# A change to a kernel

A Trainium2 kernel in raw Bass. Each change is traced through the code before it is run; then its result is given, and at the end why.

## The inputs

From the reference program:

~~~python
D_MODEL = 1024
BATCH = 1
SEQ = 1024
DEPTH = 1
DEC_BATCH = 8
DEC_SEQ = 1
PAST_LEN = 8192
PAGE_SIZE = 128
H_RET = 8
DK_RET = 64
DV_RET = 64
RET_WIDTH = H_RET * DV_RET
RET_CHUNK = 128
RET_ROPE_BASE = 10000.0
H_ATT = 8
HD_ATT = 64
ATT_WIDTH = H_ATT * HD_ATT
ATT_ROPE_THETA = 500000.0
ROT_DIMS = HD_ATT // 4
DILATIONS = ((128, 1), (512, 4), (2048, 16))
WINDOW_MAX = 2048
Q_BLOCK = 128
MIX_WIDTH = RET_WIDTH + ATT_WIDTH
PROJ_WIDTH = 4 * RET_WIDTH + 3 * ATT_WIDTH
PROJ_SPLITS = (RET_WIDTH, 2 * RET_WIDTH, 3 * RET_WIDTH, 4 * RET_WIDTH,
               4 * RET_WIDTH + ATT_WIDTH, 4 * RET_WIDTH + 2 * ATT_WIDTH)
D_FF = 2816
CONV_W = 3
PLE_DIM = 256
LN_EPS = 1e-5
ALPHA = (2 * DEPTH) ** 0.25
BETA = (8 * DEPTH) ** -0.25
kernel_name = "hymba_retnet_dilated_convffn_step"
_drawn_inputs = setup_inputs
def setup_inputs(seed: int = 0) -> dict:
    key = jax.random.key(seed)
    ks = jax.random.split(key, 22)
    f32 = jnp.float32
    win_buf = min(WINDOW_MAX, PAST_LEN)
    two_f = 2 * D_FF
    def nrm(k, shape, scale):
        return jax.random.normal(k, shape, f32) * scale
    return {
        'x_prompt': nrm(ks[0], (BATCH, SEQ, D_MODEL), 1.0),
        'x_sample': nrm(ks[1], (DEC_BATCH, DEC_SEQ, D_MODEL), 1.0),
        'cache_k_win': nrm(ks[2], (DEPTH, DEC_BATCH, win_buf, H_ATT, HD_ATT), 1.0),
        'cache_v_win': nrm(ks[3], (DEPTH, DEC_BATCH, win_buf, H_ATT, HD_ATT), 1.0),
        'state_ret': nrm(ks[4], (DEPTH, DEC_BATCH, H_RET, DK_RET, DV_RET), 0.5),
        'state_conv': nrm(ks[5], (DEPTH, DEC_BATCH, CONV_W - 1, two_f), 1.0),
        'p_prompt': nrm(ks[6], (DEPTH, BATCH, SEQ, PLE_DIM), 1.0),
        'p_sample': nrm(ks[7], (DEPTH, DEC_BATCH, DEC_SEQ, PLE_DIM), 1.0),
        'ln_in_g': 1.0 + nrm(ks[8], (D_MODEL,), 0.02),
        'ln_in_b': nrm(ks[9], (D_MODEL,), 0.02),
        'w_in': nrm(ks[10], (DEPTH, D_MODEL, PROJ_WIDTH), D_MODEL ** -0.5),
        'w_out': nrm(ks[11], (DEPTH, MIX_WIDTH, D_MODEL), BETA * MIX_WIDTH ** -0.5),
        'ln1_g': 1.0 + nrm(ks[12], (DEPTH, D_MODEL), 0.02),
        'ln1_b': nrm(ks[13], (DEPTH, D_MODEL), 0.02),
        'w_up': nrm(ks[14], (DEPTH, D_MODEL, two_f), D_MODEL ** -0.5),
        'conv_w': nrm(ks[15], (DEPTH, CONV_W, two_f), CONV_W ** -0.5),
        'conv_b': nrm(ks[16], (DEPTH, two_f), 0.02),
        'w_down': nrm(ks[17], (DEPTH, D_FF, D_MODEL), BETA * D_FF ** -0.5),
        'w_ple_gate': nrm(ks[18], (DEPTH, D_MODEL, D_MODEL), D_MODEL ** -0.5),
        'w_ple_proj': nrm(ks[19], (DEPTH, PLE_DIM, D_MODEL), BETA * PLE_DIM ** -0.5),
        'ln2_g': 1.0 + nrm(ks[20], (DEPTH, D_MODEL), 0.02),
        'ln2_b': nrm(ks[21], (DEPTH, D_MODEL), 0.02),
    }
def setup_inputs(seed=0):
    import zlib
    import numpy as np
    out = dict(_drawn_inputs(seed))
    spreads = {}
    factors = {'ln1_g': 2.824, 'ln1_b': 2.692, 'conv_b': 6.469, 'ln2_g': 2.943, 'ln2_b': 2.748}
    for name, (base, spread) in spreads.items():
        noise = np.random.default_rng([zlib.crc32(name.encode()), seed]).standard_normal(out[name].shape)
        drawn = base * np.exp(spread * noise) if base else spread * noise
        out[name] = __import__('jax').numpy.asarray(drawn.astype(out[name].dtype))
    for name, factor in factors.items():
        out[name] = (out[name] * factor).astype(out[name].dtype)
    return out
~~~

## The kernel

This version passes the check below. Parts that the changes do not touch are left out, as marked.

~~~python
from contextlib import ExitStack
import numpy as np
import concourse.bass as bass
from concourse import mybir
F32 = mybir.dt.float32
F16 = mybir.dt.float16
ALU = mybir.AluOpType
ACT = mybir.ActivationFunctionType
AX_X = mybir.AxisListType.X
ds = bass.ds
P = 128
D = 1024
SEQ = 1024
NB = 8
NT = SEQ // P
KD = D // P
H = 8
E = 64
# ... lines 19 to 22 left out
D_FF = 2816
NCH = D_FF // P
# ... lines 25 to 27 left out
S_ACT = 16.0
S_W = 64.0
UNSCALE = 1.0 / (S_ACT * S_W)
ATT_SCALE = E ** -0.5
NEG = -1e30
BASE = 4
PASSES = ((0, 0), (0, 1), (1, 0))
def build(nc, x_prompt, x_sample, cache_k, cache_v, state_ret, state_conv, p_prompt, p_sample,
# ... lines 36 to 40 left out
    with outer:
# ... lines 42 to 44 left out
        own, before = [], []
        def sems(names):
            made = [nc.alloc_semaphore(name=f"{stage[0]}_{n}") for n in names.split()]
            own.extend(made)
            return made
# ... lines 50 to 77 left out
        PS = outer.enter_context(nc.psum_tensor("PS", [P, 8, 512], F32))
        HRES = sb(outer, "HRES", [P, NT + 1, D])
        HT = sb(outer, "HT", [P, 2, KD, SEQ + NB], F16)
# ... lines 81 to 87 left out
        CW = sb(outer, "CW", [P, 4, 2 * NCH])
        CWS = sb(outer, "CWS", [P, 3, 2 * NCH])
# ... lines 90 to 93 left out
        NU = 2 * 2 * 7 * 4 * P
        FLAT = WS[:].rearrange("p a b k n -> p (a b k n)")
        UW = FLAT[:, 0:NU].rearrange("p (u a s k n) -> p u a s k n", u=2, a=2, s=7, k=4)
        SDOWN = FLAT[:, NU:].bitcast(F32)
        SPARE = FLAT[:, NU // 2:NU // 2 + 8192].bitcast(F32).rearrange("p (h s n) -> p h s n", h=2, s=4)
# ... lines 99 to 109 left out
        with ExitStack() as st:
# ... lines 111 to 120 left out
            CRAW = sb(st, "CRAW", [P, 4, P])
            SRAW = sb(st, "SRAW", [P, 2 * NB, P])
# ... lines 123 to 126 left out
            def rows(i):
                return P if order[i] < NT else NB
            with nc.Block() as block:
# ... lines 130 to 222 left out
                    def deviation(i):
                        u, n = i % 2, rows(i)
                        pool.wait_ge(var_ready, BASE + i + 1)
                        nc.gpsimd.tensor_tensor(RSTD[:n, u:u + 1], VE[:n, u:u + 1], EPSC[:n, 0:1], ALU.pow).then_inc(rstd_ready, 1)
# ... lines 227 to 237 left out
                def _(pe):
                    count_from_base(pe, 3)
                    pe.wait_ge(const_in, BASE + 32)
                    for i, t in enumerate(order):
# ... lines 242 to 245 left out
                        for k in range(KD):
                            last = nc.tensor.transpose(PS[:, 2 * u + k // 4, (k % 4) * P:(k % 4) * P + n],
                                                       HRES[:n, t, k * P:(k + 1) * P], IDENT[:n, :n])
                        last.then_inc(turned, 1)
                        if i == NT // 2 + 1:
                            pe.wait_ge(par_in, BASE + 48)
                            for j in range(4 + 2 * NB):
                                src = CRAW[:2 * NCH, j] if j < 4 else SRAW[:2 * NCH, j - 4]
# ... lines 254 to 292 left out
        with ExitStack() as st:
# ... lines 294 to 311 left out
            TB, SB, RB = PS[:, 2, 0:256], PS[:, 3:5, 0:P], PS[:, 6, 0:P]
# ... lines 313 to 566 left out
        with ExitStack() as st:
# ... lines 568 to 581 left out
            MX = sb(st, "MX", [P, 4])
            SUM = sb(st, "SUM", [P, 4])
            RCP = sb(st, "RCP", [P, 4])
            Z, OB, TB = PS[:, 0:2], PS[:, 6], PS[:, 7, 0:2 * P].rearrange("p (j n) -> p j n", j=2)
# ... lines 586 to 617 left out
            with nc.Block() as block:
# ... lines 619 to 794 left out
                def _(act):
                    count_from_base(act, 4)
                    def exponential(x):
                        w = (x // 2 % NT + 1) * P
                        act.wait_ge(masked, BASE + x + 1)
                        nc.scalar.activation(PR[:, x % 4, 0:w], PR[:, x % 4, 0:w], ACT.Exp, scale=-1.0,
                                             bias=MX[:, x % 4:x % 4 + 1], accum_out=SUM[:, x % 4:x % 4 + 1]).then_inc(exp_ready, 1)
# ... lines 802 to 818 left out
                    def split(g):
                        for n, p, c in split_of(g):
# ... lines 821 to 827 left out
                            dst, src = weights(p, c)
# ... lines 829 to 868 left out
                def _(dve):
# ... lines 870 to 885 left out
                    def low(x):
# ... lines 887 to 911 left out
                    def split(g):
                        for n, p, c in split_of(g):
                            dve.wait_ge(whi, BASE + n + 1)
                            dst, src = weights(p, c)
# ... lines 916 to 939 left out
        with ExitStack() as st:
# ... lines 941 to 963 left out
            MX = sb(st, "MX", [P, 2])
            SUM = sb(st, "SUM", [P, 2])
# ... lines 966 to 975 left out
            def mix_parts(odd, j):
                r = slice(odd * E, (odd + 1) * E)
                src = MPS[r, j * R8:(j + 1) * R8].rearrange("p (b k t) -> p t k b", b=NB, t=2)[:, odd]
# ... lines 979 to 984 left out
            MPS = PS[:, 4, 0:2 * R8]
# ... lines 986 to 988 left out
            def cached(src, b, pat):
                step = (1, 4, 16)[pat]
                return src[0, b, WIN - P * step:WIN].rearrange("(i d) h e -> i d (h e)", d=step)[:, 0]
            with nc.Block() as block:
# ... lines 993 to 1032 left out
                def _(pool):
# ... lines 1034 to 1041 left out
                    whole = [P, E // 2, E]
# ... lines 1043 to 1057 left out
                def _(dve):
# ... lines 1059 to 1120 left out
                    for odd in range(2):
                        for j in range(2):
                            src, dst = mix_parts(odd, j)
                            nc.vector.scalar_tensor_tensor(dst[:, :, 1], src, S_ACT, dst[:, :, 0], ALU.mult, ALU.subtract)
                @block.scalar
                def _(act):
# ... lines 1127 to 1137 left out
                    for odd in range(2):
                        for j in range(2):
                            src, dst = mix_parts(odd, j)
# ... lines 1141 to 1199 left out
        SLOTS = 6
        with ExitStack() as st:
# ... lines 1202 to 1205 left out
            PP = sb(st, "PP", [P, D])
# ... lines 1207 to 1211 left out
            VE = sb(st, "VE", [P, 2])
            RSTD = sb(st, "RSTD", [P, 2])
# ... lines 1214 to 1224 stand in the diff
            chunks = [w_ple_gate[0, k * P:(k + 1) * P] for k in range(KD)] + [w_ple_proj[0, k * P:(k + 1) * P] for k in range(PLE // P)]
            NW = len(chunks)
# ... lines 1227 to 1232 stand in the diff
            def th(a, t):
                return TH[:, a, :, :, ds((t - HALF) * P, P)].rearrange("p s k n -> p (s k) n")
            def rows(t):
                return P if t < NT else NB
            with nc.Block() as block:
                @block.sync
                def _(sp):
                    count_from_base(sp, 0)
                    def load_p(t):
                        if t >= 2:
                            sp.wait_ge(p_turned, BASE + t - 1)
                        src = p_prompt[0, 0, t * P:(t + 1) * P] if t < NT else p_sample[0, :, 0]
# ... lines 1245 to 1262 left out
                def _(pe):
                    count_from_base(pe, 3)
                    def turn(t):
                        n = rows(t)
# ... lines 1267 to 1275 stand in the diff
                        mm.then_inc(turned, 1)
                    def turn_p(t):
                        n = rows(t)
# ... lines 1279 to 1346 left out
                def _(act):
# ... lines 1348 to 1356 left out
                    def high_p(t):
# ... lines 1358 to 1361 left out
                        nc.scalar.activation(PT[:, t % 2, 0, :, 0:n], PB.rearrange("p (k n) -> p k n", k=2)[:, :, :n], ACT.Copy,
                                             scale=S_ACT).then_inc(phi, 1)
                    def sigmoid(t):
                        n = rows(t)
# ... lines 1366 to 1368 left out
                        src = GB if t < NT else TB
                        nc.scalar.activation(R[:n], src[:n].rearrange("p b n -> p (b n)"), ACT.Sigmoid, scale=UNSCALE).then_inc(sig_ready, 1)
# ... lines 1371 to 1380 stand in the diff
                    for c in range(KD):
# ... lines 1382 to 1396 stand in the diff
                        sigmoid(t)
                        if t < NT:
                            high_p(t + 1)
# ... lines 1400 to 1421 stand in the diff
                            pool.wait_ge(up_in, BASE + 48)
                            nc.gpsimd.tensor_tensor(US[:, 0], UP[:, 3], UP[:, 2], ALU.add).then_inc(up_chain, 1)
                            nc.gpsimd.tensor_tensor(US[:, 2], UP[:, 0], UP[:, 3], ALU.subtract)
                            pool.wait_ge(up_chain, BASE + 1)
# ... lines 1426 to 1431 stand in the diff
                def _(dve):
                    count_from_base(dve, 1)
                    def split(c):
                        dve.wait_ge(whi, BASE + c + 1)
                        nc.vector.scalar_tensor_tensor(WG[:, 1, c], STG[:, c % SLOTS], S_W, WG[:, 0, c], ALU.mult,
                                                       ALU.subtract).then_inc(wlo, 1)
# ... lines 1438 to 1453 left out
                    def norm(t):
                        n, u = rows(t), t % 2
                        dve.wait_ge(rstd_ready, BASE + t + 1)
                        nc.vector.tensor_scalar(HRES[:n, t], HRES[:n, t], MV[:n, u, 0:1], RSTD[:n, u:u + 1], ALU.subtract,
                                                ALU.mult).then_inc(xn_ready, 1)
                        dve.wait_ge(xn_ready, BASE + t + 1)
                        dve.wait_ge(ln_in, BASE + 32)
                        nc.vector.tensor_tensor(HRES[:n, t], HRES[:n, t], LNP[:n, 0], ALU.mult).then_inc(gained, 1)
                    def low(t):
                        n = rows(t)
# ... lines 1464 to 1477 stand in the diff
                                                ALU.subtract).then_inc(t_lo, 1)
                    def low_p(t):
                        n = rows(t)
                        dve.wait_ge(phi, BASE + t + 1)
                        nc.vector.scalar_tensor_tensor(PT[:, t % 2, 1, :, 0:n], PB.rearrange("p (k n) -> p k n", k=2)[:, :, :n],
                                                       S_ACT, PT[:, t % 2, 0, :, 0:n], ALU.mult, ALU.subtract).then_inc(plo, 1)
                    def add(t):
                        n = rows(t)
                        dve.wait_ge(embedded, BASE + t + 1)
                        dve.wait_ge(sig_ready, BASE + t + 1)
                        src = EB if t < NT else EB8
# ... lines 1489 to 1505 left out
                    low(0)
                    add_mix(2, 0, NB, NT)
                    low_p(0)
                    split(8)
# ... lines 1510 to 1521 stand in the diff
                            norm(t + 2)
                        if t == 1:
                            dve.wait_ge(up_hi, BASE + 1)
# ... lines 1525 to 1531 stand in the diff
                            dve.wait_ge(lo_ready, BASE + NT + 1)
                            nc.vector.tensor_copy(HTS[:].rearrange("p k a n -> p a k n"), HT[:, :, :, SEQ:])
                            dve.wait_ge(d_half, BASE + 1)
                            nc.vector.scalar_tensor_tensor(DT[:, 1], rest[:, 1], S_ACT, DT[:, 0], ALU.mult,
                                                           ALU.subtract).then_inc(hts_ready, 1)
                            dve.wait_ge(hts_ready, BASE + 1)
                            nc.vector.tensor_copy(HTD[:, :, 0], DT[:, 1]).then_inc(d_hi, 1)
                            dve.wait_ge(d_hi, BASE + 1)
                            nc.vector.tensor_tensor(HTD[:, :, 1], DT[:, 1], HTD[:, :, 0], ALU.subtract).then_inc(d_ready, 1)
# ... lines 1541 to 1546 stand in the diff
        FINAL = len(GROUPS) - 1
        SLOTS = 6
        S_G = 8.0
        UNDOWN = 1.0 / (S_G * S_W)
        T = SEQ + NB
        HS = SEQ // 2
        with ExitStack() as st:
            F = sb(st, "F", [P, 8, 4, P])
            WD = sb(st, "WD", [P, 2, SLOTS, D], F16)
            HG = sb(st, "HG", [P, 2, SLOTS, T], F16)
            C = sb(st, "C", [P, 2, T])
            UC3 = sb(st, "UC3", [P, 3, HS])
            UC = sb(st, "UC", [P, 2 + NB, 2 * NCH])
# ... lines 1560 to 1565 left out
            Y = F[:, 0:4].rearrange("p (u s) k n -> p u (s k n)", u=2)
            LNP = F[:, 4:8].rearrange("p (u s) k n -> p u (s k n)", u=2)
# ... lines 1568 to 1578 stand in the diff
            A11, A12, A22, S1, S2, S3, S4, A21 = range(8)
            T1, T2, T3, T4 = range(4)
            DB = (PS[:, 6:8], PS[:, 0:2], PS[:, 3:5])
            TILE_DB = (0, 1, 2, 0, 1, 2, 0, 2)
            LAST = (0, 1, 2, 3, NT, 4, 5, 6, 7)
            FIRST = NT * FINAL
            def X(c):
                return PS[:, 3 * (c % 2)]
            def W(c):
                return PS[:, 3 * (c % 2) + 1]
            def YB(c):
                return PS[:, 3 * (c % 2) + 2]
            def group_of(c):
                return c // SLOTS
            with nc.Block() as block:
                @block.sync
# ... lines 1595 to 1600 stand in the diff
                            cols = slice((c + 1) * P, (c + 2) * P)
# ... lines 1602 to 1610 stand in the diff
                    for j, t in enumerate(LAST[:-1]):
                        if t == 6:
                            sp.wait_ge(last_read, 1)
                            sp.dma_start(conv_p[0, 0].rearrange("r (c f) -> c r f", f=P), UO[:2 * NCH, 0:2]).then_inc(y_out, 16)
                            sp.dma_start(conv_s[0, :, 1].rearrange("b (c f) -> c b f", f=P), UO[:2 * NCH, 2:]).then_inc(y_out, 16)
# ... lines 1616 to 1628 left out
                def _(pe):
# ... lines 1630 to 1680 left out
                    def tile_part(t, db, ls, n):
                        for half in range(2):
                            for l in ls:
                                for a, b in PASSES:
                                    mm = nc.tensor.matmul(db[:, half], HG[:, a, l, t * P:(t + 1) * P], WD[:, b, l, half * 512:(half + 1) * 512],
                                                          start=(l == 0 and (a, b) == (0, 0)), stop=(l == n - 1 and (a, b) == (1, 0)))
                        return mm
# ... lines 1688 to 1693 left out
                    def sample_parts(n):
                        for half in range(2):
                            for r in range(n // 2):
                                for j in range(4):
                                    l = 2 * r + j // 2
                                    mm = nc.tensor.matmul(DB[0][32 * j:32 * j + 2 * NB, half], HGS[:, l].rearrange("p a n -> p (a n)"),
                                                          WD[:, j % 2, l, half * 512:(half + 1) * 512],
                                                          start=(r == 0), stop=(r == n // 2 - 1))
# ... lines 1702 to 1718 stand in the diff
                            pe.wait_ge(added, NT * g + (t - 2 if t < 7 else 6))
                            tile_part(t, DB[TILE_DB[t]], range(n), n).then_inc(downed, 1)
# ... lines 1721 to 1723 left out
                    def last_tiles():
                        n = len(GROUPS[FINAL])
                        pe.wait_ge(added, FIRST + 1)
                        pe.wait_ge(hgs_ready, FINAL + 1)
# ... lines 1728 to 1755 left out
                def _(act):
                    def up_high(c, sums):
                        u = c % 2
                        if c >= 2:
                            act.wait_ge(p4, c - 1)
                        if sums:
                            act.wait_ge(f_sums, c)
                            nc.scalar.activation(UW[:, u, 0, S1:S4 + 1], F[:, S1:S4 + 1], ACT.Copy, scale=S_W).then_inc(f_hi, 1)
                        else:
                            act.wait_ge(f_in, 48 * c)
                            nc.scalar.activation(UW[:, u, 0, A11:A22 + 1], F[:, A11:A22 + 1], ACT.Copy, scale=S_W).then_inc(f_hi, 1)
                    def gelu(c):
                        act.wait_ge(g_done, c + 1)
                        act.wait_ge(s_done, c + 1)
                        nc.scalar.activation(C[:, 1], C[:, 1], ACT.Gelu_apprx_tanh).then_inc(gelu_done, 1)
                    def high(c):
                        act.wait_ge(prod_ready, c + 1)
# ... lines 1773 to 1789 stand in the diff
                        act.wait_ge(p6, c + 1)
                        if c:
                            act.wait_ge(g_done, c)
# ... lines 1793 to 1823 stand in the diff
                        u = j % 2
                        act.wait_ge(rstd_ready, j + 1)
                        if j >= 2:
                            act.wait_ge(y_st[u], 16 * (j // 2))
                        for c in range(2 if t == NT - 1 else 1):
                            cols = slice(c * 512, (c + 1) * 512) if t == NT - 1 else slice(0, D)
                            act.wait_ge(gained, j + 1 + c)
                            nc.scalar.activation(Y[:n, u, cols], HRES[:n, t, cols], ACT.Identity, scale=RSTD[:n, u:u + 1]).then_inc(xn_ready, 1)
# ... lines 1832 to 1845 left out
                def _(pool):
# ... lines 1847 to 1856 left out
                    def low(c):
# ... lines 1858 to 1882 left out
                def _(dve):
                    def up_low(c, sums):
                        u, s = c % 2, slice(S1, S4 + 1) if sums else slice(A11, A22 + 1)
                        dve.wait_ge(f_hi, 2 * c if sums else 2 * c - 1)
                        nc.vector.scalar_tensor_tensor(UW[:, u, 1, s], F[:, s], S_W, UW[:, u, 0, s], ALU.mult,
                                                       ALU.subtract).then_inc(uw_lo, 1)
                    def gate_product(c):
# ... lines 1890 to 1917 stand in the diff
                            for x in range(2):
                                ch = x * NCH + c
                                rest = C[:, x, SEQ:T].unsqueeze(2)
                                mm = nc.vector.scalar_tensor_tensor(rest, ST[:, j::2, ch:ch + 1], CW[:, j, ch:ch + 1], rest, ALU.mult, ALU.add)
# ... lines 1922 to 1936 stand in the diff
                        nc.vector.scalar_tensor_tensor(HRES[:, t], DB[TILE_DB[t]].rearrange("p b n -> p (b n)"), UNDOWN, HRES[:, t],
                                                       ALU.mult, ALU.add).then_inc(added, 1)
                    def add_parts(g):
                        dve.wait_ge(parts_done, g + 1)
                        nc.vector.scalar_tensor_tensor(HRES[:, NT], DB[0].rearrange("p b n -> p (b n)"), UNDOWN, HRES[:, NT], ALU.mult,
                                                       ALU.add).then_inc(acc_done, 1)
                    def final(j, t, n):
                        u = j % 2
                        src = {3: 1, 4: 2, 5: 0, 6: 2, 7: 0}.get(t, t)
# ... lines 1946 to 2000 left out
def constants():
    f = np.float32
    def angles(pos, n_rot, base):
        half = n_rot // 2
# ... lines 2005 to 2025 left out
        for half in range(2):
# ... lines 2027 to 2053 left out
~~~

## The check

Each version is built for the chip and then run in the instruction-level simulator with its race detector on. The run must end, and the outputs must be finite and agree with the reference within bounds. A version can fail by a data race, a semaphore race, a deadlock, NaN or inf, wrong values, a read of memory that it has not written, or a refusal by the build. The simulator fills memory that was never written with NaN and refuses most reads of bytes that still belong to an earlier tile.

## Change 1, to the kernel above

~~~diff
--- before.py
+++ after.py
@@ -1214,11 +1214,11 @@
             (ln_in, whi, wlo, mixed, r_ready, stats, aggr, var_ready, rstd_ready, xn_ready, gained,
              h1_ready, turned, hi_ready, lo_ready, p_turned, phi, plo, gated, embedded, sig_ready,
              e_ready, row_ready, up_in, up_hi, parts_done, pp_ready, hts_ready, up_chain, up_sums, saved, t_half, t_diff,
-             t_ready, t_hi, t_lo, d_half, d_ready, d_hi) = sems(
+             t_ready, t_hi, t_lo, d_half, d_ready, d_hi, up_taken) = sems(
                 "ln_in whi wlo mixed r_ready stats aggr var_ready rstd_ready xn_ready gained "
                     "h1_ready turned hi_ready lo_ready p_turned phi plo gated embedded sig_ready "
                     "e_ready row_ready up_in up_hi parts_done pp_ready hts_ready up_chain up_sums saved t_half t_diff "
-                    "t_ready t_hi t_lo d_half d_ready d_hi")
+                    "t_ready t_hi t_lo d_half d_ready d_hi up_taken")
             w_in_s = sems(" ".join(f"w_in_s{c}" for c in range(SLOTS)))
             p_in = sems("p_in0 p_in1")
             TB, GB, EB, PB, EB8 = PS[:, 4:6], PS[:, 2:4], PS[:, 0:2], PS[:, 6, 0:PLE], PS[:, 6:8]
@@ -1227,6 +1227,7 @@
             UP = STG[:, 0:2].rearrange("p a (s k n) -> p (a s) k n", s=2, n=P)
             US = SPARE[:, 0].rearrange("p s (k n) -> p s k n", n=P)
             TF = SPARE[:, 1]
+            RS = SPARE[:, 0, 0:2].rearrange("p s n -> p (s n)")
             SAVE = (STG[:, 4], STG[:, 5], STG[:, 2], STG[:, 3])
             HALF = NT // 2
             SAVE_AFTER = (5, 6, 9, 10)
@@ -1267,9 +1268,6 @@
                         pe.wait_ge(h1_ready, BASE + t + 1)
                         if t:
                             pe.wait_ge(lo_ready, BASE + t)
-                            pe.wait_ge(saved, BASE + min(t, HALF))
-                        if t > HALF:
-                            pe.wait_ge(t_diff, BASE + t - HALF)
                         for k in range(KD):
                             mm = nc.tensor.transpose(TB[:, k // 4, (k % 4) * P:(k % 4) * P + n], HRES[:n, t, k * P:(k + 1) * P],
                                                      IDENT[:n, :n])
@@ -1371,10 +1369,6 @@
                     def copy_parts(src, count):
                         act.wait_ge(parts_done, BASE + count)
                         nc.scalar.activation(PP[:], src.rearrange("p b n -> p (b n)"), ACT.Copy).then_inc(pp_ready, 1)
-                    def save(t):
-                        act.wait_ge(wlo, BASE + SAVE_AFTER[t])
-                        act.wait_ge(lo_ready, BASE + t + 1)
-                        nc.scalar.activation(SAVE[t], TB.rearrange("p b n -> p (b n)"), ACT.Copy, scale=S_ACT).then_inc(saved, 1)
                     def t_high(t):
                         act.wait_ge(t_ready, BASE + t - HALF + 1)
                         nc.scalar.activation(th(0, t), TF.rearrange("p s (k n) -> p (s k) n", n=P), ACT.Copy).then_inc(t_hi, 1)
@@ -1382,15 +1376,12 @@
                         split(c)
                     copy_parts(M[0], 1)
                     high(0)
-                    save(0)
                     high_p(0)
                     for c in range(KD, NW):
                         split(c)
                     for t in range(NT + 1):
                         if t < NT:
                             high(t + 1)
-                        if t + 1 < HALF:
-                            save(t + 1)
                         if t == 1:
                             act.wait_ge(up_in, BASE + 48)
                             nc.scalar.activation(UW[:, 0, 0, 0:3], UP[:, 0:3], ACT.Copy, scale=S_W).then_inc(up_hi, 1)
@@ -1400,22 +1391,45 @@
                         if t == 2:
                             act.wait_ge(up_sums, BASE + 1)
                             nc.scalar.activation(UW[:, 0, 0, 3:7], US, ACT.Copy, scale=S_W).then_inc(up_hi, 1)
-                        if HALF <= t + 1 < NT:
-                            t_high(t + 1)
+                        if HALF < t:
+                            t_high(t - 1)
                         if t == NT - 1:
                             copy_parts(TB, 2)
                 @block.gpsimd
                 def _(pool):
                     count_from_base(pool, 2)
+                    def whole(dst, t):
+                        pool.wait_ge(lo_ready, BASE + t + 1)
+                        return nc.gpsimd.tensor_tensor(dst.rearrange("p (k n) -> p k n", n=P), HT[:, 0, :, t * P:(t + 1) * P],
+                                                       HT[:, 1, :, t * P:(t + 1) * P], ALU.add)
+                    def save(t):
+                        pool.wait_ge(wlo, BASE + SAVE_AFTER[t])
+                        whole(SAVE[t], t).then_inc(saved, 1)
                     def diff(t):
-                        pool.wait_ge(t_diff, BASE + t - HALF + 1)
-                        nc.gpsimd.tensor_tensor(TF[:, 2], TF[:, 1], SAVE[t - HALF][:, 0:512], ALU.subtract)
-                        nc.gpsimd.tensor_tensor(TF[:, 3], SAVE[t - HALF][:, 512:D], TF[:, 1], ALU.subtract).then_inc(t_ready, 1)
-                    pool.wait_ge(ln_in, BASE + 32)
-                    for t in range(NT + 1):
+                        u = t - HALF
+                        if u:
+                            pool.wait_ge(t_lo, BASE + u)
+                        else:
+                            pool.wait_ge(up_taken, BASE + 1)
+                        whole(RS, t).then_inc(t_half, 1)
+                        pool.wait_ge(saved, BASE + HALF)
+                        pool.wait_ge(t_half, BASE + 2 * u + 1)
+                        nc.gpsimd.tensor_tensor(TF[:, 2], RS[:, 512:D], RS[:, 0:512], ALU.subtract).then_inc(t_half, 1)
+                        nc.gpsimd.tensor_tensor(TF[:, 0], RS[:, 0:512], SAVE[u][:, 0:512], ALU.subtract)
+                        pool.wait_ge(t_half, BASE + 2 * u + 2)
+                        nc.gpsimd.tensor_tensor(TF[:, 1], TF[:, 2], SAVE[u][:, 0:512], ALU.add).then_inc(t_diff, 1)
+                        pool.wait_ge(t_diff, BASE + u + 1)
+                        nc.gpsimd.tensor_tensor(TF[:, 3], SAVE[u][:, 512:D], TF[:, 1], ALU.subtract).then_inc(t_ready, 1)
+                    def deviation(t):
                         n, u = rows(t), t % 2
                         pool.wait_ge(var_ready, BASE + t + 1)
                         nc.gpsimd.tensor_tensor(RSTD[:n, u:u + 1], VE[:n, u:u + 1], EPSC[:n, 0:1], ALU.pow).then_inc(rstd_ready, 1)
+                    pool.wait_ge(ln_in, BASE + 32)
+                    deviation(0)
+                    for t in range(NT + 1):
+                        n, u = rows(t), t % 2
+                        if t < NT:
+                            deviation(t + 1)
                         pool.wait_ge(gained, BASE + t + 1)
                         nc.gpsimd.tensor_tensor(HRES[:n, t], HRES[:n, t], LNP[:n, 1], ALU.add).then_inc(h1_ready, 1)
                         if t == 3:
@@ -1426,6 +1440,8 @@
                             nc.gpsimd.tensor_tensor(US[:, 1], US[:, 0], UP[:, 0], ALU.subtract).then_inc(up_chain, 1)
                             pool.wait_ge(up_chain, BASE + 2)
                             nc.gpsimd.tensor_tensor(US[:, 3], UP[:, 1], US[:, 1], ALU.subtract).then_inc(up_sums, 1)
+                        if 0 < t <= HALF:
+                            save(t - 1)
                         if t > HALF:
                             diff(t - 1)
                 @block.vector
@@ -1464,14 +1480,6 @@
                         dve.wait_ge(hi_ready, BASE + t + 1)
                         nc.vector.scalar_tensor_tensor(HT[:, 1, :, t * P:t * P + n], TB.rearrange("p b (k n) -> p (b k) n", k=4)[:, :, :n],
                                                        S_ACT, HT[:, 0, :, t * P:t * P + n], ALU.mult, ALU.subtract).then_inc(lo_ready, 1)
-                    def diff(t):
-                        dve.wait_ge(saved, BASE + HALF)
-                        if t > HALF:
-                            dve.wait_ge(t_lo, BASE + t - HALF)
-                        nc.vector.scalar_tensor_tensor(TF[:, 0], TB[:, 0], S_ACT, SAVE[t - HALF][:, 0:512], ALU.mult,
-                                                       ALU.subtract).then_inc(t_half, 1)
-                        dve.wait_ge(t_half, BASE + t - HALF + 1)
-                        nc.vector.scalar_tensor_tensor(TF[:, 1], TB[:, 1], S_ACT, TF[:, 0], ALU.mult, ALU.subtract).then_inc(t_diff, 1)
                     def t_low(t):
                         dve.wait_ge(t_hi, BASE + t - HALF + 1)
                         nc.vector.tensor_tensor(th(1, t), TF.rearrange("p s (k n) -> p (s k) n", n=P), th(0, t),
@@ -1510,12 +1518,8 @@
                     split(9)
                     spread(2)
                     for t in range(NT + 1):
-                        if HALF <= t < NT:
-                            t_low(t)
                         if t < NT:
                             low(t + 1)
-                        if HALF <= t + 1 < NT:
-                            diff(t + 1)
                         if t + 3 <= NT:
                             spread(t + 3)
                         if t + 2 <= NT:
@@ -1525,7 +1529,8 @@
                             nc.vector.scalar_tensor_tensor(UW[:, 0, 1, 0:3], UP[:, 0:3], S_W, UW[:, 0, 0, 0:3], ALU.mult, ALU.subtract)
                         if t == 3:
                             dve.wait_ge(up_hi, BASE + 2)
-                            nc.vector.scalar_tensor_tensor(UW[:, 0, 1, 3:7], US, S_W, UW[:, 0, 0, 3:7], ALU.mult, ALU.subtract)
+                            nc.vector.scalar_tensor_tensor(UW[:, 0, 1, 3:7], US, S_W, UW[:, 0, 0, 3:7], ALU.mult,
+                                                           ALU.subtract).then_inc(up_taken, 1)
                         if t == NT - 1:
                             rest = TB.rearrange("p b (k n) -> p b k n", k=4)[:, :, :, 0:NB]
                             nc.vector.tensor_scalar(DT[:, 0], rest[:, 0], S_ACT, None, ALU.mult).then_inc(d_half, 1)
@@ -1541,6 +1546,8 @@
                         if t < NT:
                             low_p(t + 1)
                         add(t)
+                        if HALF < t:
+                            t_low(t - 1)
         end_stage()
         stage[0] = "ffn"
         GROUPS = (tuple(range(0, 6)), tuple(range(6, 12)), tuple(range(12, 18)), tuple(range(18, NCH)))
@@ -1568,11 +1575,11 @@
             UO = UC3[:].rearrange("p s n -> p (s n)")[:, 0:(2 + NB) * P].rearrange("p (r n) -> p r n", n=P)
             UC_X = UC[:].rearrange("p r (x c) -> p x r c", x=2)
             (ln_in, f_in, f_hi, uw_lo, f_chain, f_sums, p1, p2, p3, p4, p5, p6, p7, snap_a, snap_b, snap_d, c11_done, c22_done, c21_done,
-             s_parts, zp_ready, s_sum, s_first, s_tap1, s_done, first_a, tap1_a, a_done, first_g, tap1_g, g_done, gelu_done, prod_ready,
+             s_parts, zp_ready, s_sum, s_first, s_tap1, s_done, first_a0, first_a1, tap0_a, tap1_a, a_done, first_g, tap1_g, g_done, gelu_done, prod_ready,
              hi_ready, lo_ready, d_in, d_hi, wd_lo, downed, added, hgs_ready, parts_done, acc_done, s_summed,
              stats, aggr, var_ready, rstd_ready, xn_ready, gained, y_ready, y_out, last_turned, last_read, y_end) = sems(
                 "ln_in f_in f_hi uw_lo f_chain f_sums p1 p2 p3 p4 p5 p6 p7 snap_a snap_b snap_d c11_done c22_done c21_done "
-                "s_parts zp_ready s_sum s_first s_tap1 s_done first_a tap1_a a_done first_g tap1_g g_done gelu_done prod_ready "
+                "s_parts zp_ready s_sum s_first s_tap1 s_done first_a0 first_a1 tap0_a tap1_a a_done first_g tap1_g g_done gelu_done prod_ready "
                 "hi_ready lo_ready d_in d_hi wd_lo downed added hgs_ready parts_done acc_done s_summed "
                 "stats aggr var_ready rstd_ready xn_ready gained y_ready y_out last_turned last_read y_end")
             y_st = sems("y_st0 y_st1")
@@ -1595,6 +1602,9 @@
                 def _(sp):
                     sp.dma_start(conv_s[0, :, 0], state_conv[0, :, 1]).then_inc(y_out, 16)
                     for c in range(NCH):
+                        if c:
+                            sp.wait_ge(wd_lo, c)
+                        sp.dma_start(SDOWN, w_down[0, c * P:(c + 1) * P]).then_inc(d_in, 16)
                         if c + 1 < NCH:
                             if c:
                                 sp.wait_ge(uw_lo, 2 * c)
@@ -1602,9 +1612,6 @@
                             sp.dma_start(F[:, A11:A12 + 1].rearrange("p s k n -> p (s k) n"), w_up_v[:, :, 0, cols]).then_inc(f_in, 16)
                             sp.dma_start(F[:, A21], w_up_v[:, 0:4, 1, cols]).then_inc(f_in, 16)
                             sp.dma_start(F[:, A22], w_up_v[:, 4:8, 1, cols]).then_inc(f_in, 16)
-                        if c:
-                            sp.wait_ge(wd_lo, c)
-                        sp.dma_start(SDOWN, w_down[0, c * P:(c + 1) * P]).then_inc(d_in, 16)
                     sp.wait_ge(uw_lo, 2 * (NCH - 1))
                     for j, v in ((0, ln2_g), (1, ln2_b)):
                         sp.dma_start(LNP[:, j], v.broadcast_to([P, D])).then_inc(ln_in, 16)
@@ -1702,17 +1709,22 @@
                         mm.then_inc(parts_done, 1)
                     def down(g):
                         c, n = GROUPS[g][-1], len(GROUPS[g])
+                        ahead = 3 if g == FINAL else 2
                         pe.wait_ge(lo_ready, c)
                         pe.wait_ge(wd_lo, c)
                         tile_part(0, DB[0], range(n - 1), n)
                         pe.wait_ge(s_done, c)
                         tile_part(1, DB[1], range(n - 1), n)
+                        if ahead == 3:
+                            pe.wait_ge(a_done, c + 1)
+                            pe.wait_ge(s_done, c + 1)
+                            tile_part(2, DB[2], range(n - 1), n)
                         pe.wait_ge(lo_ready, c + 1)
                         pe.wait_ge(wd_lo, c + 1)
-                        for t in range(2):
+                        for t in range(ahead):
                             tile_part(t, DB[t], (n - 1,), n).then_inc(downed, 1)
-                        pe.wait_ge(s_done, c + 1)
-                        tile_part(2, DB[2], range(n), n).then_inc(downed, 1)
+                        if ahead == 2:
+                            tile_part(2, DB[2], range(n), n).then_inc(downed, 1)
                     def middle_tiles(g):
                         n = len(GROUPS[g])
                         for t in range(3, NT):
@@ -1773,17 +1785,50 @@
                         if group_of(c):
                             act.wait_ge(parts_done, group_of(c))
                         nc.scalar.activation(HG[:, 0, c % SLOTS], C[:, 0], ACT.Copy).then_inc(hi_ready, 1)
+                    def down_high(c):
+                        act.wait_ge(d_in, 16 * (c + 1))
+                        if group_of(c):
+                            act.wait_ge(parts_done, group_of(c))
+                        nc.scalar.activation(WD[:, 0, c % SLOTS], SDOWN, ACT.Copy, scale=S_W).then_inc(d_hi, 1)
+                    def tap_g(c):
+                        ch = slice(c + NCH, c + NCH + 1)
+                        act.wait_ge(c22_done, c + 1)
+                        act.wait_ge(c21_done, c + 1)
+                        if c:
+                            act.wait_ge(prod_ready, c)
+                        nc.scalar.activation(C[:, 1, 0:SEQ], UC3[:, 1:3].rearrange("p s n -> p (s n)"), ACT.Identity, scale=CWS[:, 2, ch],
+                                             bias=CW[:, 3, ch]).then_inc(first_g, 1)
+                    def tap_a(c, half):
+                        ch = slice(c, c + 1)
+                        if half:
+                            act.wait_ge(p3, c + 1)
+                            nc.scalar.activation(C[:, 0, HS:SEQ], X(c), ACT.Identity, scale=CWS[:, 2, ch], bias=CW[:, 3, ch]).then_inc(first_a1, 1)
+                            return
+                        act.wait_ge(c11_done, c + 1)
+                        if c:
+                            act.wait_ge(lo_ready, c)
+                        nc.scalar.activation(C[:, 0, 0:HS], UC3[:, 0], ACT.Identity, scale=CWS[:, 2, ch], bias=CW[:, 3, ch]).then_inc(first_a0, 1)
+                    def tap_samples(c):
+                        act.wait_ge(s_sum, c + 1)
+                        if c:
+                            act.wait_ge(lo_ready, c)
+                            act.wait_ge(prod_ready, c)
+                        for x in range(2):
+                            ch = slice(c + x * NCH, c + x * NCH + 1)
+                            mm = nc.scalar.activation(C[:, x, SEQ:T], W(c)[:, x * NB:(x + 1) * NB], ACT.Identity, scale=CWS[:, 2, ch],
+                                                      bias=CW[:, 3, ch])
+                        mm.then_inc(s_first, 1)
                     def step(c, first, last):
-                        g, ch = group_of(c), slice(c, c + 1)
-                        ch_g = slice(c + NCH, c + NCH + 1)
-                        more = c + 1 < NCH
-                        if more:
-                            up_high(c + 1, False)
+                        if not first:
+                            tap_g(c - 1)
                         act.wait_ge(p1, c + 1)
                         if c:
                             act.wait_ge(a_done, c)
                         nc.scalar.activation(UC3[:, 0], X(c), ACT.Copy).then_inc(snap_a, 1)
-                        if more:
+                        if first:
+                            down_high(c)
+                        if c + 1 < NCH:
+                            up_high(c + 1, False)
                             up_high(c + 1, True)
                         if not first:
                             gelu(c - 1)
@@ -1793,31 +1838,17 @@
                         nc.scalar.activation(UC3[:, 1], X(c), ACT.Copy).then_inc(snap_b, 1)
                         if not first:
                             high(c - 1)
-                        act.wait_ge(d_in, 16 * (c + 1))
-                        if g:
-                            act.wait_ge(parts_done, g)
-                        nc.scalar.activation(WD[:, 0, c % SLOTS], SDOWN, ACT.Copy, scale=S_W).then_inc(d_hi, 1)
                         act.wait_ge(p5, c + 1)
                         nc.scalar.activation(UC3[:, 2], X(c), ACT.Copy).then_inc(snap_d, 1)
                         act.wait_ge(s_parts, c + 1)
                         nc.scalar.activation(ZP[:], PS[:, 6, 0:2 * P], ACT.Copy).then_inc(zp_ready, 1)
-                        act.wait_ge(c11_done, c + 1)
-                        if c:
-                            act.wait_ge(lo_ready, c)
-                        nc.scalar.activation(C[:, 0, 0:HS], UC3[:, 0], ACT.Identity, scale=CWS[:, 2, ch], bias=CW[:, 3, ch])
-                        act.wait_ge(p3, c + 1)
-                        nc.scalar.activation(C[:, 0, HS:SEQ], X(c), ACT.Identity, scale=CWS[:, 2, ch], bias=CW[:, 3, ch]).then_inc(first_a, 1)
-                        act.wait_ge(s_sum, c + 1)
-                        nc.scalar.activation(C[:, 0, SEQ:T], W(c)[:, 0:NB], ACT.Identity, scale=CWS[:, 2, ch], bias=CW[:, 3, ch])
-                        if c:
-                            act.wait_ge(prod_ready, c)
-                        nc.scalar.activation(C[:, 1, SEQ:T], W(c)[:, NB:2 * NB], ACT.Identity, scale=CWS[:, 2, ch_g],
-                                             bias=CW[:, 3, ch_g]).then_inc(s_first, 1)
-                        act.wait_ge(c21_done, c + 1)
-                        act.wait_ge(c22_done, c + 1)
-                        nc.scalar.activation(C[:, 1, 0:SEQ], UC3[:, 1:3].rearrange("p s n -> p (s n)"), ACT.Identity, scale=CWS[:, 2, ch_g],
-                                             bias=CW[:, 3, ch_g]).then_inc(first_g, 1)
+                        tap_a(c, 0)
+                        if not last:
+                            down_high(c + 1)
+                        tap_a(c, 1)
+                        tap_samples(c)
                         if last:
+                            tap_g(c)
                             gelu(c)
                             high(c)
                     def scale(j, t, n):
@@ -1890,28 +1921,30 @@
                         dve.wait_ge(gelu_done, c + 1)
                         dve.wait_ge(a_done, c + 1)
                         nc.vector.scalar_tensor_tensor(C[:, 0], C[:, 0], S_G, C[:, 1], ALU.mult, ALU.mult).then_inc(prod_ready, 1)
-                    def tap(x, j, c, src, first, n):
-                        dst = C[:, x, first + 2 - j:first + 2 - j + n]
-                        return nc.vector.scalar_tensor_tensor(dst, src[:, 0:n], CWS[:, j, x * NCH + c:x * NCH + c + 1], dst, ALU.mult, ALU.add)
-                    def step(c, first, last):
-                        if c + 1 < NCH:
-                            up_low(c + 1, False)
-                            up_low(c + 1, True)
-                        if not first:
-                            gate_product(c - 1)
+                    def tap(x, j, c, src, at, n):
+                        dst = C[:, x, at + 2 - j:at + 2 - j + n]
+                        return nc.vector.scalar_tensor_tensor(dst, src, CWS[:, j, x * NCH + c:x * NCH + c + 1], dst, ALU.mult, ALU.add)
+                    def down_low(c):
                         dve.wait_ge(d_hi, c + 1)
                         nc.vector.scalar_tensor_tensor(WD[:, 1, c % SLOTS], SDOWN, S_W, WD[:, 0, c % SLOTS], ALU.mult, ALU.subtract).then_inc(wd_lo, 1)
-                        dve.wait_ge(snap_d, c + 1)
-                        nc.vector.tensor_tensor(UC3[:, 2], UC3[:, 2], YB(c), ALU.add).then_inc(c22_done, 1)
-                        dve.wait_ge(p2, c + 1)
-                        nc.vector.tensor_tensor(UC3[:, 0], UC3[:, 0], W(c), ALU.add).then_inc(c11_done, 1)
-                        dve.wait_ge(first_a, c + 1)
-                        nc.vector.tensor_scalar(UC[:, 0:2, c:c + 1], X(c)[:, HS - 2:].unsqueeze(2), UNSCALE, None, ALU.mult)
-                        tap(0, 1, c, UC3[:, 0], 0, HS).then_inc(tap1_a, 1)
-                        tap(0, 1, c, X(c), HS, HS - 1).then_inc(tap1_a, 1)
+                    def taps_a(c):
+                        low, top = UC3[:, 0], X(c)
+                        dve.wait_ge(first_a0, c + 1)
+                        tap(0, 1, c, low[:, 0:HS - 1], 0, HS - 1).then_inc(tap0_a, 1)
+                        dve.wait_ge(tap0_a, c + 1)
+                        tap(0, 0, c, low[:, 0:HS - 2], 0, HS - 2)
+                        dve.wait_ge(first_a1, c + 1)
+                        nc.vector.tensor_scalar(UC[:, 0:2, c:c + 1], top[:, HS - 2:].unsqueeze(2), UNSCALE, None, ALU.mult)
+                        tap(0, 1, c, low[:, HS - 1:HS], HS - 1, 1).then_inc(tap1_a, 1)
+                        tap(0, 1, c, top[:, 0:HS - 1], HS, HS - 1).then_inc(tap1_a, 1)
                         dve.wait_ge(tap1_a, 2 * c + 2)
-                        tap(0, 0, c, UC3[:, 0], 0, HS)
-                        tap(0, 0, c, X(c), HS, HS - 2).then_inc(a_done, 1)
+                        tap(0, 0, c, low[:, HS - 2:HS], HS - 2, 2)
+                        tap(0, 0, c, top[:, 0:HS - 2], HS, HS - 2).then_inc(a_done, 1)
+                    def gate_sum(c):
+                        dve.wait_ge(p4, c + 1)
+                        nc.vector.tensor_tensor(UC3[:, 1], UC3[:, 1], YB(c), ALU.add).then_inc(c21_done, 1)
+                        nc.vector.tensor_scalar(UC[:, 0:2, c + NCH:c + NCH + 1], UC3[:, 2, HS - 2:].unsqueeze(2), UNSCALE, None, ALU.mult)
+                    def taps_samples(c):
                         dve.wait_ge(s_first, c + 1)
                         nc.vector.tensor_scalar(UC_X[:, :, 2:, c], W(c)[:, 0:2 * NB].rearrange("p (x b) -> p x b", x=2), UNSCALE, None, ALU.mult)
                         for j in (1, 0):
@@ -1922,15 +1955,34 @@
                                 mm.then_inc(s_tap1 if j or not x else s_done, 1)
                             if j:
                                 dve.wait_ge(s_tap1, 3 * c + 2)
-                        dve.wait_ge(p4, c + 1)
-                        nc.vector.tensor_tensor(UC3[:, 1], UC3[:, 1], YB(c), ALU.add).then_inc(c21_done, 1)
+                    def taps_g(c):
                         both = UC3[:, 1:3].rearrange("p s n -> p (s n)")
-                        nc.vector.tensor_scalar(UC[:, 0:2, c + NCH:c + NCH + 1], UC3[:, 2, HS - 2:].unsqueeze(2), UNSCALE, None, ALU.mult)
                         dve.wait_ge(first_g, c + 1)
-                        tap(1, 1, c, both, 0, SEQ - 1).then_inc(tap1_g, 1)
+                        tap(1, 1, c, both[:, 0:SEQ - 1], 0, SEQ - 1).then_inc(tap1_g, 1)
                         dve.wait_ge(tap1_g, c + 1)
-                        tap(1, 0, c, both, 0, SEQ - 2).then_inc(g_done, 1)
+                        tap(1, 0, c, both[:, 0:SEQ - 2], 0, SEQ - 2).then_inc(g_done, 1)
+                    def step(c, first, last):
+                        if not first:
+                            gate_sum(c - 1)
+                            taps_samples(c - 1)
+                        down_low(c)
+                        if not first:
+                            taps_g(c - 1)
+                        if c + 1 < NCH:
+                            up_low(c + 1, False)
+                        if not first:
+                            gate_product(c - 1)
+                        if c + 1 < NCH:
+                            up_low(c + 1, True)
+                        dve.wait_ge(snap_d, c + 1)
+                        nc.vector.tensor_tensor(UC3[:, 2], UC3[:, 2], YB(c), ALU.add).then_inc(c22_done, 1)
+                        dve.wait_ge(p2, c + 1)
+                        nc.vector.tensor_tensor(UC3[:, 0], UC3[:, 0], W(c), ALU.add).then_inc(c11_done, 1)
+                        taps_a(c)
                         if last:
+                            gate_sum(c)
+                            taps_samples(c)
+                            taps_g(c)
                             gate_product(c)
                     def add(g, t):
                         dve.wait_ge(downed, NT * g + t + 1)
~~~

### Trace

1. The hunks, in order.
 - Embed-stage semaphores: adds `up_taken`.
 - `RS` is named over `SPARE[:, 0, 0:2]`, which is the first half of `US`.
 - PE `turn`: the waits on `saved` and `t_diff` go.
 - Scalar engine: `save` goes, and `t_high(t - 1)` runs at t = 5..8.
 - Pool: gains `whole`, `save`, a new `diff` and an early `deviation(t + 1)`.
 - Vector: `diff` goes, `t_low(t - 1)` moves to the end of the trip, and `up_taken` is incremented.
 - ffn semaphores: `first_a` becomes `first_a0`/`first_a1`, and `tap0_a` is added.
 - sp: the `SDOWN` load moves ahead of the `F` loads.
 - PE `down`: three tiles run ahead in the final group.
 - Scalar `step`: taps are split into functions, `tap_g` runs a step late, and `down_high(c + 1)` runs a step early.
 - Vector `step`: gate taps, sample taps and `gate_sum` run a step late.

2. The removed PE waits guarded `TB` (banks 4 and 5) against the scalar `save` and the vector `diff`. Neither reads `TB` now. The remaining readers of a tile that a later `turn` overwrites are `high` and `low`, and `low` waits on `hi_ready` before its own read. `pe.wait_ge(lo_ready, BASE + t)` therefore covers both.

3. Does `RS` overwrite `US` while it is still read? The first `diff` (t = 4, u = 0) waits `up_taken >= BASE + 1`. That is incremented by the vector read of `US`, which itself waited `up_hi >= BASE + 2`, the end of the scalar read. Both readers are finished by then.

4. `SAVE[t]` slots are `STG` 4, 5, 2, 3. With ten chunks over six slots, their last users are chunks 4, 5, 8 and 9. `SAVE_AFTER = (5, 6, 9, 10)` on `wlo` matches these exactly. `whole` reads both halves of `HT` after `lo_ready >= BASE + t + 1`. Its operands are all in SBUF, as Pool requires.

5. The algebra of `diff`, with B for the later tile and A for the saved one. The old code gave TF0 = Blo - Alo, TF1 = Bhi - TF0, TF2 = TF1 - Alo = Bhi - Blo, and TF3 = Ahi - TF1. The new code gives TF2 = Bhi - Blo, TF0 = Blo - Alo, TF1 = TF2 + Alo, and TF3 = Ahi - TF1. These are equal. `t_half` steps to 2u+1 and then 2u+2, which are the values waited for. For u >= 1, `t_lo >= BASE + u` frees both `TF` and `RS`; at u = 3 the `t_half` values are 7 and 8.

6. Could the early `deviation(t + 1)` block Pool or overwrite `RSTD`? It needs `var_ready` t+2. The printed vector loop issues `spread(t + 3)` on trip t, so `spread(t + 1)` runs on trip t-2, ahead of `norm(t)`. The previous reader of that `RSTD` column is `norm(t - 1)`, and Pool's preceding trip waited `gained >= BASE + t`. The prelude holding `spread(0)` and `spread(1)` is left out. What is printed after `low(0)` contains neither `norm(0)` nor `norm(1)`, so both stand earlier, with their spreads.

7. The chain across engines at t = 5 and 6. Pool trip 5 runs `diff(4)`, which needs `lo_ready` 5 (vector trip 3) and `up_taken` (vector trip 3). Scalar trip 5 then runs `t_high(4)`, and vector trip 5 ends with `t_low(4)`. Pool trip 6 adds `HRES` tile 6 before `diff(5)` waits `t_lo`, so vector trip 5 can run `low(6)`. On the last trip, `diff(7)` waits `t_lo` 3 from vector trip 7, whose `low(8)` is fed by Pool's add before that `diff`. There is no cycle here.

8. ffn, sp order. `SDOWN` for c waits `wd_lo >= c`, which is `down_low(c - 1)` in vector step c-1. That waits `d_hi` c, which comes from the scalar `down_high(c - 1)`, in scalar step c-2 (step 0 for c = 1). Only then does the `F` load for c+1 wait `uw_lo >= 2c`. For c = 0 and 1 the values are reachable.

9. Scalar `step`, now. First trip: step 0 runs `snap_a`, `down_high(0)`, both `up_high(1)` calls, the snaps, `tap_a(0, 0)`, `down_high(1)`, `tap_a(0, 1)` and `tap_samples(0)`. `group_of(1)` is 0, so `down_high(1)` waits only `d_in >= 32`. sp reaches that after `wd_lo >= 1`, and vector step 0 starts with `down_low(0)`. Step 0 runs through.

10. A middle trip, c = 5, the last chunk of group 0, since `GROUPS[0]` is `range(0, 6)`. After `tap_a(5, 0)` comes `if not last: down_high(c + 1)`, that is `down_high(6)`. `group_of(6) = 6 // 6 = 1`, so `act.wait_ge(parts_done, group_of(c))` requires `parts_done >= 1`. Ffn waits carry no `BASE`. Who can raise it to 1 at that point?

11. `mm.then_inc(parts_done, 1)` closes the function just before `down`, at the body level of `sample_parts(n)`. Vector `add_parts(g)` waits `parts_done, g + 1`, so there is one increment per group. With n = 6, `sample_parts` multiplies `HGS[:, l]` and `WD[:, j % 2, l, ...]` for l = 0..5. It therefore needs the gated samples of chunk 5. The PE call order and the writer of `HGS` are left out. The data need is nevertheless fixed, because the passing kernel could not give right sums from a `HGS[:, 5]` taken before chunk 5's product.

12. Chunk 5's product is `gate_product(5)`, with `dve.wait_ge(gelu_done, c + 1)` and `dve.wait_ge(a_done, c + 1)`, both 6. `a_done` 6 is the end of `taps_a(5)`, which waits `first_a1 >= 6`. `first_a1` 6 is incremented by `tap_a(5, 1)`, which stands after `down_high(6)` on the scalar queue. The sample values also start in `tap_samples(5)`, later still, and `high(5)` comes only in step 6. The Trainium skill's PSUM page calls ScalarE's queue strict FIFO, so a blocked wait holds everything behind it.

13. Could the wait be met by an earlier group or a starting value? Group 0 is the first group, and the original stage used the same threshold, `if g: act.wait_ge(parts_done, g)`. There it stood in step 6, after `high(c - 1)` = `high(5)`, so chunk 5 was already on its way. Moving the call a step earlier left the threshold in place but put it ahead of its own producers. The wait is also a real need: chunk 6 reuses `WD` slot 0, which group 0's parts still read.

14. The cycle is: scalar `down_high(6)` waits `parts_done` 1; PE parts of group 0 wait for chunk 5's samples; `gate_product(5)` waits `a_done` 6; `taps_a(5)` waits `first_a1` 6; scalar `tap_a(5, 1)` sits behind `down_high(6)`. No timing opens it.

15. Is anything met before step 5?
 - `taps_a` writes columns 1..HS-1 from `UC3[:, 0]` with tap 1, then 2..HS-1 with tap 0 after `tap0_a`, while the scalar engine writes HS..SEQ-1, so the columns are disjoint.
 - Element HS-1 of tap 1 lands on column HS, and it waits `first_a1`.
 - `snap_a` waits `a_done` c before it overwrites `UC3[:, 0]`.
 - `gelu` waits `g_done` before `snap_b` overwrites `UC3[:, 1]`.
 - Scalar reads of W(c) meet vector reads of X(c) in another bank.
 PE's bank-reuse waits are left out and cannot be checked. The final-group `down` change lies after the stall.

16. Forecast: the embed-stage rewrite appears sound. The run should stop in the ffn stage at chunk 5, with the scalar engine waiting for `parts_done` 1. This is certain on every schedule, and no printed line shows an earlier fault.

Verdict before the run: it deadlocks (chance of passing: 3 in 100).

### Result

The version passed the check. It also gave the right result on a Trainium2 chip.

## Why change 1 passed

A near version deadlocked:

~~~text
DeadlockException: Deadlock detected!
simulate(): machine quiescent with 7 timeline(s) still parked — deadlock:
  Core 0: PL waits for DVE, DVE waits for PL.
  The program has branches, so an instruction said to be still to come may never run.
  Core 0: PL is stuck at I-10146 (EventSemaphore, just before kernel.py:1403): mixer_t_lo (Sem116) is 4 and must be >= 5. DVE I-10397 (TensorTensor, kernel.py:1480) would add 1, but comes 8 instructions after I-10384, where DVE is stuck; 3 more instructions would add to it.
[cut]
~~~

From that version to this one:

~~~diff
--- before.py
+++ after.py
@@ -1421,9 +1421,14 @@
                         pool.wait_ge(t_diff, BASE + u + 1)
                         nc.gpsimd.tensor_tensor(TF[:, 3], SAVE[u][:, 512:D], TF[:, 1], ALU.subtract).then_inc(t_ready, 1)
-                    pool.wait_ge(ln_in, BASE + 32)
-                    for t in range(NT + 1):
+                    def deviation(t):
                         n, u = rows(t), t % 2
                         pool.wait_ge(var_ready, BASE + t + 1)
                         nc.gpsimd.tensor_tensor(RSTD[:n, u:u + 1], VE[:n, u:u + 1], EPSC[:n, 0:1], ALU.pow).then_inc(rstd_ready, 1)
+                    pool.wait_ge(ln_in, BASE + 32)
+                    deviation(0)
+                    for t in range(NT + 1):
+                        n, u = rows(t), t % 2
+                        if t < NT:
+                            deviation(t + 1)
                         pool.wait_ge(gained, BASE + t + 1)
                         nc.gpsimd.tensor_tensor(HRES[:n, t], HRES[:n, t], LNP[:n, 1], ALU.add).then_inc(h1_ready, 1)
~~~

The easiest place to break was the loop between Pool and the vector engine in the embed stage. `diff(5)`, on Pool trip 6, waits `t_lo, BASE + u` with u = 1. `t_low(4)`, at the end of vector trip 5, provides that count. Earlier in the same vector trip stands `norm(7)`, which waits `rstd_ready` for `deviation(7)`.

In the near version the deviation ran at the head of its own trip, so `deviation(7)` stood in Pool trip 7, behind `diff(5)`. Each engine then waited for the other. The message fits: Pool has `mixer_t_lo` at 4 and needs 5, which with `BASE = 4` is u = 1. The TensorTensor that would add 1 comes 8 instructions after the point where DVE is stuck. That point is likely the wait in `norm(7)`; the printed part names no line for it.

`deviation(t + 1)`, at the top of the Pool trip, keeps it right. `deviation(7)` is now issued in trip 6, before `diff(5)`. Its input comes from `spread(7)` in vector trip 4. The deciding rule comes from the code and the message: an engine held at a wait issues nothing behind it. The chip's right result is a separate observation.

The trace in hindsight. Step 10 went wrong. It read `if not last: down_high(c + 1)` as if `last` meant the final chunk, so that `down_high(6)` ran in step 5. The calls of `step` are left out, and the meaning was assumed. The printed code points to the last chunk of a group: the same body tests `c + 1 < NCH` separately, and `if first: down_high(c)` would otherwise serve only chunk 0. With that meaning step 5 skips `down_high(6)` and itself runs `tap_g(5)`, `gelu(5)` and `high(5)`. Step 6 then issues `down_high(6)`, after chunk 5's producers on the scalar queue. The cycle in step 14 does not exist.

Steps 12 and 13 err likewise: `high(5)` runs in step 5, and `down_high(6)` stands behind `tap_a(5, 1)` on the scalar queue, not ahead of it. The stall that steps 15 and 16 rely on therefore does not come. Step 9's account of step 0 stands. Step 8 shares the misreading: where chunk c-1 opens a group (c = 7, 13, 19), `down_high(c - 1)` runs in scalar step c-1, not c-2, though the waits it lists can still be met.

Steps 6 and 7 accepted the embed stage correctly, but never set `norm(7)` before `t_low(4)`, so the reason for the early `deviation` was missed.

To carry over. When a change makes a Pool step wait for a late vector step of the previous trip, list what that vector trip waits on from Pool and check that Pool issues it first. Before calling a deadlock through a flag such as `last`, establish its scope from the other tests in the same body.
